# A change to a kernel

A Trainium2 kernel in raw Bass. Each change is traced through the code before it is run; then its result is given, and at the end why.

## The inputs

From the reference program:

~~~python
D_MODEL = 1024
BATCH = 1
SEQ = 256
DEPTH = 2
N_MIXERS = 2
N_MAMBA = (DEPTH + 1) // 2
N_MOBA = DEPTH // 2
SSM_EXPAND = 2
SSM_D_INNER = SSM_EXPAND * D_MODEL
SSM_HEAD_DIM = 64
SSM_HEADS = SSM_D_INNER // SSM_HEAD_DIM
SSM_GROUPS = 8
SSM_HEADS_PER_GROUP = SSM_HEADS // SSM_GROUPS
SSM_STATE = 128
SSM_CONV = 4
SSM_CHUNK = 256
SSM_CONV_DIM = SSM_D_INNER + 2 * SSM_GROUPS * SSM_STATE
SSM_IN_DIM = SSM_D_INNER + SSM_CONV_DIM + SSM_HEADS
ATTN_HEAD_DIM = 64
ATTN_HEADS = D_MODEL // ATTN_HEAD_DIM
MOBA_BLOCK = 256
MOBA_TOPK = 3
MOBA_Q_CHUNK = 16
ALIBI_MAX_BIAS = 8.0
D_FF = 2816
RMS_EPS = 1e-6
N_A_LAYERS = (DEPTH + 1) // 2
N_B_LAYERS = DEPTH // 2
Q_BLOCK = 128
SB_HEADS = 16
SB_HEAD_DIM = D_MODEL // SB_HEADS
DSA_HEADS = 16
DSA_LATENT = 128
DSA_V_DIM = D_MODEL // DSA_HEADS
IDX_HEADS = 8
IDX_DIM = 64
TOPK_MAX = 256
DSA_IN = DSA_HEADS * DSA_LATENT + DSA_LATENT + IDX_HEADS * IDX_DIM + IDX_DIM + IDX_HEADS
NUM_BUCKETS = 32
MAX_DISTANCE = 128
CONV_W = 3
def setup_inputs(seed=0):
    out = dict(first_inputs(seed))
    for name, value in second_inputs(seed + 1).items():
        if name != "x":
            out[name + "_2"] = value
    return out
def setup_inputs(seed=0):
    import zlib
    import numpy as np
    out = dict(_drawn_inputs(seed))
    spreads = {}
    factors = {'ssm_conv_b': 6.287,
     'ssm_d': 5.198,
     'ssm_norm_w': 3.286,
     'ada_b_2': 3.425,
     'norm_mix_2': 3.035,
     'norm_ffn_2': 2.69,
     'dsa_q_norm_2': 8.0,
     'dsa_k_norm_2': 8.0,
     'ffn_conv_b_2': 8.0}
    for name, (base, spread) in spreads.items():
        noise = np.random.default_rng([zlib.crc32(name.encode()), seed]).standard_normal(out[name].shape)
        drawn = base * np.exp(spread * noise) if base else spread * noise
        out[name] = __import__('jax').numpy.asarray(drawn.astype(out[name].dtype))
    for name, factor in factors.items():
        out[name] = (out[name] * factor).astype(out[name].dtype)
    return out
~~~

## The kernel

This version passes the check below. Parts that the changes do not touch are left out, as marked.

~~~python
from contextlib import ExitStack
import numpy as np
import concourse.bass as bass
from concourse import mybir
F32 = mybir.dt.float32
F32R = mybir.dt.float32r
BF16 = mybir.dt.bfloat16
ALU = mybir.AluOpType
ACT = mybir.ActivationFunctionType
AX = mybir.AxisListType
P = 128
T = 256
D = 1024
KT = D // P
DFF = 2816
HD = 64
NFB = DFF // 256
# ... lines 18 to 25 left out
RESCALED = 6
# ... lines 27 to 35 left out
STAGES = ["ffn", "mamba", "ffn", "ffn", "moba", "ffn", "sb", "cffn", "dsa", "cffn"]
NJOB = len(STAGES)
GROUP_HEADS = 4
GROUPS = {"ffn": NFB, "cffn": NFB, "mamba": 8, "moba": 4, "sb": 4, "dsa": 4}
NBLK = {"ffn": 3 * NFB, "cffn": 3 * NFB, "mamba": 32, "moba": 16, "sb": 16, "dsa": 15}
# ... lines 41 to 52 left out
PARAMS, NPARAM = offsets(PARAM_COLS)
# ... lines 54 to 57 left out
def constants():
# ... lines 59 to 74 left out
    put("fold", p % 32 == c % 32)
# ... lines 76 to 83 left out
    put("onehot", np.arange(32)[:, None] == bucket[None, :])
    return out
def score_bank(kind, i):
# ... lines 87 to 92 stand in the diff
        for q in range(16):
            out.append(("item", 16 * (job - 1) + q))
            if q == 1:
                out, held = out + held, []
        out += [("fold", (job, 0)), ("fold", (job, 1))]
        held = [("fold", (job, 2)), ("fold", (job, 3))]
# ... lines 99 to 105 left out
    for st in MODS_OF:
# ... lines 107 to 116 left out
class Plan:
    def __init__(self, stages):
# ... lines 119 to 123 left out
        for st, kind in enumerate(stages):
# ... lines 125 to 130 left out
            for st in range(len(stages)):
                self.base[name].setdefault(st, 0)
            self.base[name][len(stages)] = total[name]
# ... lines 134 to 143 stand in the diff
            out |= {"silu": g, "mul": g, "ahi": g, "alo": g}
        if kind == "cffn":
            out |= {"cid": 2 * g, "tap1": 2 * g, "tap2": 2 * g}
        if kind == "mamba":
# ... lines 148 to 151 left out
        if kind in ("moba", "sb", "dsa"):
            out |= {"sc": 4 * g, "qev": g, "lg": 4 * g, "ptp": 4 * g, "ptc": 4 * g, "pv": 2 * g,
                    "ahi": 2 * g, "alo": 2 * g}
        if kind in ("moba", "sb"):
            out |= {"kev": g, "vev": g}
        if kind in ("moba", "dsa"):
            out |= {"mx": 4 * g, "nm": 4 * g, "ex": 4 * g, "rc": 4 * g, "prs": 4 * g}
        if kind == "sb":
            out |= {"ab": 4 * g, "ea": 4 * g, "la": 4 * g, "lk": 4 * g, "prb": 4 * g, "arg": 4 * g}
        if kind == "dsa":
            out |= {"bm": g - 1, "qev2": g, "pre": 3, "wir": 1, "wic": 1, "wip": 1, "relp": 1, "wiv": 1, "relv": 1, "ix": 8, "rel": 8,
                    "isc": 10, "top": 32, "msk": 2, "ksq": 1, "kss": 1, "klr": 2, "gkq": 1, "kn": 1,
                    "ltp": 1, "ltc": 1, "qsq": 2 * g, "qss": g, "qlr": 2 * g, "ol": 2 * g, "olc": 2 * g, "wu": g}
        return out
class Steps:
    def __init__(self, eng, plan, sems):
        self.eng, self.plan, self.sems = eng, plan, sems
        self.trips = 1
    def loop(self, a, b):
        self.trips = b - a
        with self.eng.Fori(a, b) as i:
            yield i
        self.trips = 1
    def inc(self, name, ins):
        ins.then_inc(self.sems[name], 1)
        self.plan.tally[name] = self.plan.tally.get(name, 0) + self.trips
        return ins
    def wait(self, name, st, i=0, a=0, b=0):
        v = self.plan.base[name][st] + b + 1
        v = i * a + v if a else v
        if isinstance(v, int) and v <= 0:
            return
        self.eng.wait_ge(self.sems[name], v)
    def block(self, st, i=0, a=0, b=0):
        return self.plan.first[st] + b + i * a
def build(nc, weights, mods, params, consts, xin, out, stages=None):
    stages = stages or STAGES
    plan = Plan(stages)
    NST = len(stages)
    with ExitStack() as ctx:
        def sb(name, shape, dt=F32):
            return ctx.enter_context(nc.sbuf_tensor(name, shape, dt))
# ... lines 194 to 200 left out
        h_hi = sb("h_hi", [P, KT, T], F32R)
# ... lines 202 to 205 left out
        def h_lo(kk):
            return h_lo_rest[:, kk - 1, :] if kk else h_lo_first[:, :]
        work = sb("work", [P, KT * T])
        work3 = work[:, :].rearrange("p (k t) -> p k t", k=KT)
# ... lines 210 to 212 left out
        modv = sb("modv", [P, NJOB, 24])
# ... lines 214 to 220 left out
        rstd = sb("rstd", [P, T])
# ... lines 222 to 232 left out
        bank = [ctx.enter_context(nc.psum_tensor(f"bank{n}", [P, 512], F32)) for n in range(8)]
        scratch = nc.dram_tensor("scratch", (16, 384), F32, kind="Internal").ap()
        biases = nc.dram_tensor("biases", (P, 16, T), F32, kind="Internal").ap()
        def sem(name):
            return ctx.enter_context(nc.semaphore("s_" + name))
        sems = {n: sem(n) for n in list(plan.total) + ["blk", "whi", "wlo", "macc", "const", "cact", "xst", "late", "mo", "go", "gmods", "half", "half_lo", "part"]}
# ... lines 239 to 274 left out
        sqa = view(3840, 2, T)
# ... lines 276 to 287 left out
        S = work[:, 0:1536].rearrange("p (h c) -> p h c", h=4)
# ... lines 289 to 304 left out
        block = ctx.enter_context(nc.Block())
        @block.sync
        def _(eng):
            k = Steps(eng, plan, sems)
            for n in range(KT - 2):
                if n >= 4:
                    eng.wait_ge(sems["mo"], n - 3)
                eng.dma_start(first_mod[n % 4], mods[n][:, 0:2048]).then_inc(s_mo[n % 4], 16)
# ... lines 313 to 316 left out
            for n, (chunk, c) in enumerate(LATE_MODS):
                eng.wait_ge(sems["mo"], chunk - 3)
                eng.dma_start(first_mod[chunk % 4][:, c], mods[chunk][:, c]).then_inc(s_late_mod[n], 16)
# ... lines 320 to 328 left out
            def load_mod(q):
                if q < 16 * (NST - 1):
# ... lines 331 to 335 left out
                    if q in HELD and q % 4 < 2:
                        k.wait("fold", 2, b=2 + q % 4)
                    eng.dma_start(modw[q % 4], mods[KT + q // 2][:, half * 1536:(half + 1) * 1536]).then_inc(s_modw[q % 4], 16)
# ... lines 339 to 356 left out
            for m in range(KT):
                eng.wait_ge(sems["xup"], plan.base["xup"][NST - 1] + m + 1)
# ... lines 359 to 361 left out
        def _(eng):
            k = Steps(eng, plan, sems)
# ... lines 364 to 381 left out
            def gate_weights(rnd):
# ... lines 383 to 386 left out
                for n in range(4):
                    eng.dma_start(gatew[:, n, :], mods[4 * rnd + n][:, 2048:3072]).then_inc(s_gate, 16)
            def split(st, i=0, a=0, b=0):
                g = k.block(st, i, a, b + AHEAD)
                if g >= plan.nblk:
# ... lines 392 to 398 left out
                k.wait(name[0], st, i, a, b)
                return k.inc(name[1], eng.activation(out_, out_, ACT.Exp, scale=-0.5))
            def norm(st):
# ... lines 402 to 410 stand in the diff
                    if final:
                        k.inc("sq", eng.activation(sq2[:, m, :], x[:, m, :], ACT.Square, scale=par_("gfin", m, 1)))
                if st == 0:
                    first_split()
                k.wait("ss", st)
                if not final:
                    rs(rstd[:, :], bank[6][:, 0:T], 1.0 / D, eps_c, ("ln", "rstd"), st)
                else:
                    k.inc("ln", eng.activation(rstd[:, :], bank[6][:, 0:T], ACT.Ln, bias=eps_c, scale=1.0 / D))
                    k.wait("ln", st)
                    k.inc("ms2", eng.activation(rstd2, rstd[:, :], ACT.Exp, scale=-1.0))
                    k.inc("rstd", eng.activation(rstd[:, :], rstd[:, :], ACT.Exp, scale=-0.5))
                    k.wait("ms2", st, b=1)
                    rs(rstd2, rstd2, 1.0 / D, eps_c, ("ln", "rstd"), st, b=1)
                for m in range(KT):
                    k.wait("t", st, b=m)
                    k.inc("hhi", eng.activation(h_hi[:, m, :], work3[:, m, :], ACT.Identity,
                                                bias=modv[:, st, m:m + 1]))
# ... lines 429 to 431 left out
            def ffn(st):
                def gate(i, a, b):
                    split(st, i, a, b)
                    eng.wait_ge(sems["blk"], k.block(st, i, a, b) + 1)
# ... lines 436 to 442 left out
                def hi(i, a, b):
                    final = i == NFB - 1
                    if (a or b) and not final:
                        eng.wait_ge(sems["blk"], k.block(st, i, a, b) + 1)
# ... lines 447 to 460 left out
            def cffn(st):
# ... lines 462 to 472 left out
                def gate(i, a, b):
                    split(st, i, a, b)
                    eng.wait_ge(sems["blk"], k.block(st, i, a, b) + 1)
                    taps(i, 0)
                def up(i, a, b):
# ... lines 478 to 480 left out
                    eng.wait_ge(sems["blk"], k.block(st, i, a, b) + 1)
                    taps(i, 1)
                def hi(i, a, b):
                    final = i == NFB - 1
                    if (a or b) and not final:
                        eng.wait_ge(sems["blk"], k.block(st, i, a, b) + 1)
# ... lines 487 to 499 left out
            def done(st, i, a, b):
                eng.wait_ge(sems["blk"], k.block(st, i, a, b) + 1)
            def mamba(st):
# ... lines 503 to 573 left out
            def heads(st, kind):
# ... lines 575 to 601 left out
                def pt(i, h):
                    if h % 2 == 0:
                        k.wait("pv", st, i, 2, -2 + h // 2 - 1)
                    if kind == "sb":
                        k.wait("arg", st, i, 4, h - 4)
# ... lines 607 to 630 left out
                def body(i, a, b, more):
# ... lines 632 to 636 left out
                    if kind == "dsa":
                        k.wait("qev", st, i, 1, 0)
# ... lines 639 to 644 left out
                    if kind == "dsa":
                        evac("qev2", Q[:, 2:4, :], bank[5])
                        k.wait("qev2", st, i, 1, 0)
# ... lines 648 to 660 left out
                        k.wait("qss", st, i, 1, 0)
# ... lines 662 to 709 left out
            def sparse_front(st):
                two = dict(a=2)
# ... lines 712 to 750 left out
        def _(eng):
            k = Steps(eng, plan, sems)
# ... lines 753 to 767 left out
            def late_split(st, part):
                g, c = plan.first[st] + 1, (slice(0, 1536), slice(1536, 2048))[part]
                eng.wait_ge(sems["whi"], g + 1)
                eng.tensor_tensor(w_lo[g % NW][:, c], raw[g % NRAW][:, c], w_hi[g % NW][:, c],
                                  ALU.subtract).then_inc(sems[("part", "wlo")[part]], 1)
            def first_split(part):
                c = (slice(0, 1024), slice(1024, 2048))[part]
                eng.wait_ge(sems[("half", "whi")[part]], 1)
                eng.tensor_tensor(w_lo[0][:, c], raw[0][:, c], w_hi[0][:, c],
                                  ALU.subtract).then_inc(sems[("half_lo", "wlo")[part]], 1)
            def fold(j, n):
# ... lines 779 to 785 left out
                else:
                    k.wait("fold", j, b=n - 2)
                    k.inc("fold", eng.tensor_reduce(folded[j % 3][:, f],
                                                    flat.rearrange("p (b c) -> p b c", c=32), AX.X, ALU.add))
# ... lines 790 to 799 left out
            def item(q):
                m, c = macc[:, 1536 * (q % 2):1536 * (q % 2 + 1)], cact[:, KT + q // 2:KT + q // 2 + 1]
                eng.wait_ge(s_modw[q % 4], 16 * (q // 4) + 16)
                if q % 16 < 2:
                    if q < 2:
                        k.wait("mods", 0)
                    else:
                        k.wait("fold", q // 16, b=q % 2)
# ... lines 808 to 822 left out
            def first_gate_fold(n):
# ... lines 824 to 826 left out
                else:
                    eng.tensor_reduce(gfold, gtr.rearrange("p (b c) -> p b c", c=32), AX.X,
                                      ALU.add).then_inc(sems["go"], 1)
# ... lines 830 to 836 left out
            def modulation(st):
                k.wait("mods", st)
                mv = modv[:, st, :]
                if st:
                    ins = tiles(st, 0, 24, 0)
                else:
                    eng.wait_ge(s_head, 16)
                    ins = eng.tensor_tensor(mv[:, 0:16], bank[7][:, 0:16], par_("modb", 0, 16), ALU.add)
                ins.then_inc(sems["xst"], 1)
                eng.wait_ge(sems["xst"], 2 * st + 1)
                if st and stages[st] == "ffn":
                    eng.tensor_scalar(mv[:, 16:24], mv[:, 16:24], 0.5, None, ALU.mult)
                eng.tensor_scalar(gs[:, st, :], mv[:, 8:16], 1.0, None, ALU.add).then_inc(sems["xst"], 1)
                eng.wait_ge(sems["xst"], 2 * st + 2)
                k.inc("modv", eng.tensor_tensor(gs[:, st, :], gs[:, st, :], par_("g", 8 * st, 8), ALU.mult))
            def norm(st):
                final = st == RESCALED
                r = rstd[:, :]
                if not final:
                    k.wait("rstd", st)
                else:
# ... lines 858 to 860 left out
                    k.wait("rstd", st, b=1)
# ... lines 862 to 865 left out
                k.wait("modv", st)
# ... lines 867 to 872 left out
                for m in range(KT):
                    k.wait("hhi", st, b=m)
                    k.inc("hlo", eng.scalar_tensor_tensor(
                        out=h_lo(m), in0=work3[:, m, :], scalar=modv[:, st, m:m + 1],
                        in1=h_hi[:, m, :], op0=ALU.add, op1=ALU.subtract))
                if st:
                    late_split(st, 1)
                if final:
                    for m in range(KT):
                        k.inc("xfin", eng.scalar_tensor_tensor(
                            out=x[:, m, :], in0=x[:, m, :], scalar=par_("gfin", m, 1), in1=rstd[:, :],
# ... lines 884 to 886 left out
            def residual(st):
                if st == 0:
# ... lines 889 to 891 left out
                    eng.tensor_scalar(modv[:, 0, 16:24], modv[:, 0, 16:24], 0.5, None,
                                      ALU.mult).then_inc(sems["go"], 1)
                    eng.wait_ge(sems["go"], KT + 4)
                token = stages[st] == "mamba"
# ... lines 896 to 919 stand in the diff
                        half = bank[two[0] // 2][:, :].rearrange("p (a t) -> p a t", a=2)
                        k.inc("xr", eng.tensor_tensor(work3[:, two[0]:two[0] + 2, :], half,
                                                      r2.unsqueeze(1).to_broadcast([P, 2, T]), ALU.mult))
                        k.wait("xr", st, b=two[0] // 2)
                    for m in two:
# ... lines 925 to 931 stand in the diff
            def ffn(st):
                def gate(i, a, b):
                    split(st, i, a, b)
                def up(i, a, b):
                    split(st, i, a, b)
                    eng.wait_ge(sems["blk"], k.block(st, i, a, b) + 1)
# ... lines 938 to 941 left out
                def lo(i):
                    final = i == NFB - 1
                    k.wait("ahi", st, i, 1, 0)
# ... lines 945 to 950 stand in the diff
                up(0, 0, 1)
                lo(0)
                for n in range(1, NFB):
# ... lines 954 to 961 left out
            def cffn(st):
# ... lines 963 to 965 left out
                def taps(i, up):
                    b, dst = bank[5 if up else 4], cu if up else cg
                    k.wait("cid", st, i, 2, up)
                    for tap, name in ((1, "tap1"), (0, "tap2")):
# ... lines 970 to 972 left out
                        for m in range(2):
                            ins = eng.scalar_tensor_tensor(
                                out=dst[:, m, lag:T], in0=b[:, m * T:(m + 1) * T - lag],
                                scalar=cw(i, 22 * up + m, tap), in1=dst[:, m, lag:T], op0=ALU.mult, op1=ALU.add)
# ... lines 977 to 987 left out
                def lo(i):
                    final = i == NFB - 1
                    k.wait("ahi", st, i, 1, 0)
# ... lines 991 to 997 stand in the diff
                        split(st, i, a, b)
                        lo(i)
                gate(0, 0, 0)
                up(0, 0, 1)
                lo(0)
                for n in range(1, NFB):
# ... lines 1004 to 1009 left out
            def mamba(st):
                two = dict(a=2)
                k.inc("sq0", eng.memset(sqa, 0.0))
# ... lines 1013 to 1042 left out
                def cum():
# ... lines 1044 to 1049 left out
                    lo = slice(32, 64)
# ... lines 1051 to 1089 left out
                def lo(i):
# ... lines 1091 to 1150 left out
            def heads(st, kind):
# ... lines 1152 to 1195 left out
                def arg(i, h):
                    if kind == "sb":
                        k.wait("ptp", st, i, 4, h - 4)
                        k.inc("arg", eng.tensor_tensor(S[:, h, :], S[:, h, :], bank[7 - h % 2][:, 0:384], ALU.subtract))
# ... lines 1200 to 1204 left out
                def mask_bias(i):
# ... lines 1206 to 1208 left out
                    for c0, c1, bb in ((0, 128, 128), (128, 384, 0)):
                        ins = eng.tensor_tensor(masked[:, :, c0:c1], bias[:, :, bb:bb + c1 - c0],
                                                maskb[:, c0:c1].unsqueeze(1).to_broadcast([P, 4, c1 - c0]), ALU.add)
# ... lines 1212 to 1221 stand in the diff
                        if more:
                            out_lo(i, 0)
                            out_lo(i, 1)
                            if i < n - 1:
                                split(st, i, a, b + 2)
                    else:
                        split(st, i, a, b + 2)
                        if more:
                            out_lo(i, 0)
                            arg(i, 2)
                            arg(i, 3)
                            out_lo(i, 1)
                    softmax(i, 0)
                    for h in range(4):
# ... lines 1236 to 1239 left out
                        if h == 3 and kind == "sb" and i == n - 1:
                            arg(n, 0)
                        finish(i, h)
                    if kind == "moba" and more:
# ... lines 1244 to 1265 left out
            def sparse_front(st):
# ... lines 1267 to 1305 left out
                k.inc("msk", eng.tensor_tensor(maskb, isc, con_("causal"), ALU.add))
            programs = {"ffn": ffn, "cffn": cffn, "mamba": mamba, "moba": lambda st: heads(st, "moba"),
                        "sb": lambda st: heads(st, "sb"), "dsa": lambda st: heads(st, "dsa")}
            eng.wait_ge(sems["cact"], 1)
            for n in range(KT - 2):
# ... lines 1311 to 1313 left out
                else:
                    eng.wait_ge(sems["mo"], n)
                    ins = eng.scalar_tensor_tensor(out=macc[:, 0:2048], in0=first_mod[n % 4], scalar=cact[:, n:n + 1],
                                                   in1=macc[:, 0:2048], op0=ALU.mult, op1=ALU.add)
                ins.then_inc(sems["mo"], 1)
            for n, (chunk, cols) in enumerate(LATE_MODS):
                eng.wait_ge(s_late_mod[n], 16)
                eng.wait_ge(sems["mo"], KT - 2 + n)
                for c in (slice(512, 1024), slice(0, 512)) if n == 3 else (cols,):
                    eng.scalar_tensor_tensor(out=macc[:, c], in0=first_mod[chunk % 4][:, c],
                                             scalar=cact[:, chunk:chunk + 1], in1=macc[:, c],
                                             op0=ALU.mult, op1=ALU.add).then_inc(sems["mo"], 1)
            first_split(0)
            modulation(0)
# ... lines 1328 to 1336 stand in the diff
            def begin(st, i, a, b):
                if st == 0 and isinstance(i, int) and i == 0 and b == 0:
                    eng.wait_ge(sems["half_lo"], 1)
                elif st == 0 and isinstance(i, int) and i == 0 and b == 1:
                    eng.wait_ge(sems["whi"], k.block(0, b=1) + 1)
                elif st and isinstance(i, int) and i == 0 and b == 1:
                    eng.wait_ge(sems["part"], st)
                else:
                    eng.wait_ge(sems["wlo"], k.block(st, i, a, b) + 1)
                s = k.block(st, 0 if a % NW == 0 else i, a, b) % NW
# ... lines 1347 to 1351 left out
            def gemm(dst, st, i=0, a=0, b=0, tokens=False, first=False, between=None):
                hi, lo = [w.rearrange("p (k n) -> p k n", k=KT) for w in begin(st, i, a, b)]
                both = [(m, slice(m * P, (m + 1) * P), dst[:, m * T:(m + 1) * T]) for m in range(2)]
                if first:
                    for kk in range(KT):
                        k.wait("hhi", st, b=kk)
                        for m, part, d in both:
                            eng.matmul(d, hi[:, kk, part], h_hi[:, kk, :], start=kk == m == 0, stop=False,
# ... lines 1360 to 1363 left out
                    for kk in range(0 if st else KT):
                        if kk == 4:
                            eng.wait_ge(sems["wlo"], 1)
                        for m, part, d in both:
                            eng.matmul(d, lo[:, kk, part], h_hi[:, kk, :], start=False, stop=False,
                                       skip_group_check=True)
                    for kk in range(KT):
                        k.wait("hlo", st, b=kk)
                        for m, part, d in both:
                            mm = eng.matmul(d, hi[:, kk, part], h_lo(kk), start=False, stop=kk == KT - 1,
                                            skip_group_check=True)
                elif st == 0 and isinstance(i, int) and i == 0 and b == 1:
                    for kk in range(KT):
                        for m, part, d in both:
                            eng.matmul(d, hi[:, kk, part], h_lo(kk), start=kk == m == 0, stop=False,
                                       skip_group_check=True)
                            eng.matmul(d, hi[:, kk, part], h_hi[:, kk, :], start=False, stop=False,
                                       skip_group_check=True)
                    eng.wait_ge(sems["wlo"], k.block(0, b=1) + 1)
                    for kk in range(KT):
                        for m, part, d in both:
                            mm = eng.matmul(d, lo[:, kk, part], h_hi[:, kk, :], start=False, stop=kk == KT - 1,
                                            skip_group_check=True)
                else:
                    for m, part, d in both:
                        if m and between:
                            between()
# ... lines 1391 to 1397 stand in the diff
                                eng.matmul(d, hi[:, kk, part], h_lo(kk), start=True, stop=False)
                                eng.matmul(d, hi[:, kk, part], h_hi[:, kk, :], start=False, stop=False)
                                eng.matmul(d, lo[:, kk, part], h_hi[:, kk, :], start=False, stop=False)
                            else:
                                mm = three(d, hi[:, kk, part], lo[:, kk, part], h_hi[:, kk, :], h_lo(kk),
                                           kk == 0, kk == KT - 1)
                mm.then_inc(sems["blk"], 1)
            def gemm_out(st, i=0, a=0, b=0, ready=None, fresh=False):
                hi, lo = [w.rearrange("p (k n) -> p k n", k=2) for w in begin(st, i, a, b)]
                for kk in range(2):
                    ready(kk)
                    for m in range(KT):
                        part = slice(m * P, (m + 1) * P)
                        mm = three(acc(m), hi[:, kk, part], lo[:, kk, part], a_hi[:, kk, :], a_lo[:, kk, :],
                                   fresh and kk == m % 2 == 0, False, True)
                mm.then_inc(sems["blk"], 1)
            def first_modulation():
# ... lines 1415 to 1418 left out
                k.inc("mods", mm)
            def modulation(st):
                k.wait("fold", st, b=3)
                k.wait("modv", st - 1)
                k.inc("mods", eng.matmul(bank[7][:, 0:96], con_("fold"), folded[st % 3][:, 0:96], start=True, stop=True))
            def squares(st, pair):
                final = st == RESCALED
                for m in (2 * pair, 2 * pair + 1):
                    for r in range(2 if final else 1):
                        k.wait("sq", st, b=(2 * m + r) if final else m)
                        mm = eng.matmul(bank[6][:, r * T:(r + 1) * T], con_("ones"), (sq2 if r else work3)[:, m, :],
                                        start=m == r == 0, stop=m == KT - 1, skip_group_check=True)
                if pair == 3:
# ... lines 1432 to 1438 stand in the diff
                            m, b = what
                            k.wait("sqa", st, b=2 * b + r if kinds == 2 else b)
                        else:
                            m = what
                            k.wait("sq", st, b=2 * m + r if kinds == 2 else m)
                        mm = eng.matmul(bank[6][:, r * T:(r + 1) * T], con_("ones"), (sq2 if r else work3)[:, m, :],
                                        start=n == r == 0, stop=n == len(order) - 1, skip_group_check=True)
                k.inc("ss", mm)
            def fill(st):
                hi = begin(st, 0, 0, 0)[0].rearrange("p (k n) -> p k n", k=KT)
                for n in range(FILL.get(st, 14)):
                    eng.matmul(bank[5][:, 0:T], hi[:, n % KT, 0:P], hi[:, n % KT, :], start=True, stop=True)
            def norm(st):
                if st == 0:
                    for pair in range(4):
                        squares(0, pair)
                    for m in range(2):
                        eng.matmul(bank[5][:, 0:T], con_("ones"), work3[:, m, :], start=True, stop=True)
                    first_modulation()
            def ffn(st):
                kind = stages[st]
                free4, per4, free5, per5 = ("silu", 1, "mul", 1) if kind == "ffn" else ("tap2", 2, "tap2", 2)
# ... lines 1461 to 1475 left out
                for i in k.loop(2, NFB - 1):
                    gate(i, 3, -1)
                    up(i, 3, 0)
                    down(i, 3, 1)
# ... lines 1480 to 1485 stand in the diff
                hi, lo = [w.rearrange("p (k n) -> p k n", k=2) for w in begin(st, 0, 0, NBLK[stages[st]] - 1)]
                k.wait("alo", st, b=2 * GROUPS[stages[st]] - 2)
                for m in range(m0, m1):
                    part = slice(m * P, (m + 1) * P)
                    three(acc(m), hi[:, 0, part], lo[:, 0, part], a_hi[:, 0, :], a_lo[:, 0, :], False, False, True)
            def last(st, ready, early=0, token_squares=None):
                hi, lo = [w.rearrange("p (k n) -> p k n", k=2) for w in begin(st, 0, 0, NBLK[stages[st]] - 1)]
                ffn = stages[st] in ("ffn", "cffn")
                ahi, alo = (z_hi, z_lo) if ffn else (a_hi, a_lo)
                more = st + 1 < NST
                if st == 0:
                    eng.wait_ge(sems["const"], 1)
                    eng.wait_ge(sems["late"], 2)
# ... lines 1499 to 1519 stand in the diff
                    elif m == 7:
                        mm.then_inc(sems["blk"], 1)
                if more and not token:
                    summed_squares(st + 1)
                elif more:
# ... lines 1525 to 1529 left out
            def mamba(st):
                def timestep():
                    k.wait("rstd", st)
                    for kk in range(KT):
                        ws = slice(40 * kk, 40 * kk + 32)
                        mm = three(bank[6][0:32, 0:T], ws_hi[:, ws], ws_lo[:, ws], h_hi[:, kk, :], h_lo(kk),
# ... lines 1536 to 1612 left out
                n = GROUPS["mamba"]
# ... lines 1614 to 1618 left out
                def token_squares():
                    k.wait("yac", st, b=n - 1)
                    eng.matmul(bank[6][:, 0:T], ones, sqa[:, 0, :], start=True, stop=False)
                    k.inc("rs2p", eng.matmul(bank[6][:, 0:T], ones, sqa[:, 1, :], start=False, stop=True))
                k.wait("dec", st, b=4 * n - 1)
# ... lines 1624 to 1640 stand in the diff
                    elif kind == "sb":
# ... lines 1642 to 1651 stand in the diff
                        r, m = slice(HD * (h % 2), HD * (h % 2) + HD), h // 2
                        if kind == "moba":
                            eng.matmul(b[:, 0:P], Q[r, m, 0:P], KB[r, m, 0:P], start=True, stop=True)
                            mm = eng.matmul(b[:, P:384], Q[r, m, P:T], KB[r, m, :], start=True, stop=True)
                        elif kind == "sb":
                            eng.matmul(b[:, 0:T], KB[r, m, 0:P], Q[r, m, :], start=True, stop=True)
                            mm = eng.matmul(b[:, T:384], KB[r, m, P:T], Q[r, m, P:T], start=True, stop=True)
                        else:
                            if h == 3:
                                k.wait("qlr", st, i, 2, 1)
                            if i == 0:
                                k.wait("kn", st)
                            eng.matmul(b[:, 0:P], Q[:, h, 0:P], kn[:, 0:P], start=True, stop=False,
                                       skip_group_check=True)
                            mm = eng.matmul(b[:, P:384], Q[:, h, P:T], kn, start=False, stop=i > 0,
                                            skip_group_check=True)
                            if i == 0:
                                k.wait("msk", st, b=1)
                                mm = eng.matmul(b[:, 0:384], ident_b, maskb, start=False, stop=True,
                                                skip_group_check=True)
                        k.inc("sc", mm)
# ... lines 1673 to 1721 left out
                def body(i, a, b, more):
# ... lines 1723 to 1731 left out
                    if more:
                        k.wait("qev", st, i, 1, 0)
                        values(i, 0)
                        turn(i, 2)
                        turn(i, 3)
                    if kind == "dsa":
                        if more:
# ... lines 1739 to 1754 stand in the diff
                if kind == "dsa":
                    sparse_front(st)
                    body(0, 0, 3, False)
# ... lines 1758 to 1785 left out
                last(st, lambda: k.wait("alo", st, b=2 * n - 1), early=7 if kind == "dsa" else 4)
            def sparse_front(st):
                def index_scores(heads):
                    k.wait("pre", st, b=1 if heads[0] < 4 else 2)
# ... lines 1790 to 1796 left out
                k.wait("modv", st)
# ... lines 1798 to 1802 left out
                o, _ = PARAMS["relb"]
# ... lines 1804 to 1833 left out
def pack(inp):
# ... lines 1835 to 1849 left out
    def ffn(i, j):
# ... lines 1851 to 1856 left out
    def mamba():
# ... lines 1858 to 1878 left out
    mods = np.concatenate([f["mod_w"].reshape(6, D, 3 * D),
                           f["ada_w_2"].reshape(2, D, 2, 3 * D).transpose(0, 2, 1, 3).reshape(4, D, 3 * D)])
    mods = mods.reshape(NJOB * KT, P, 3 * D)
# ... lines 1882 to 1897 left out
    order = [t for g in range(8) for t in (2 * g, 2 * g + 1, 16 + g, 24 + g)]
# ... lines 1899 to 1921 left out
~~~

## The check

Each version is built for the chip and then run in the instruction-level simulator with its race detector on. The run must end, and the outputs must be finite and agree with the reference within bounds. A version can fail by a data race, a semaphore race, a deadlock, NaN or inf, wrong values, a read of memory that it has not written, or a refusal by the build. The simulator fills memory that was never written with NaN and refuses most reads of bytes that still belong to an earlier tile.

## Change 1, to the kernel above

~~~diff
--- before.py
+++ after.py
@@ -87,6 +87,12 @@
     if kind == "dsa":
         return 4, 6, 5, 7
     return (5, 6, 7, 4) if i else (4, 5, 6, 7)
+def out_order(st):
+    if st + 1 >= len(STAGES) or STAGES[st] == "mamba" or st + 1 == RESCALED:
+        return tuple(range(KT))
+    return 6, 0, 1, 2, 3, 4, 5, 7
+def six_first(st):
+    return out_order(st)[0] == 6
 def side_list(st):
     out, held = [], []
     for job in MODS_OF.get(st, ()):
@@ -134,10 +140,10 @@
         self.total = total
     def steps(self, st, kind):
         g = GROUPS[kind]
-        out = {"fold": 4 if st else 0, "mods": 1, "modv": 1, "pair": 3, "xup": 8, "sq": 8, "ss": 1, "ln": 1, "rstd": 1,
+        out = {"fold": 4 if st else 0, "mods": 1, "modv": 1, "pair": 4 if six_first(st) else 3, "xup": 8, "sq": 8, "ss": 1, "ln": 1, "rstd": 1,
                "t": 8, "hhi": 8, "hlo": 8, "ahi": 0, "alo": 0}
         if st and self.stages[st - 1] != "mamba":
-            out |= {"sqa": 4 if st == RESCALED else 3}
+            out |= {"sqa": 4 if st == RESCALED else 5}
         if st == RESCALED:
             out |= {"sq": 16, "ln": 2, "rstd": 2, "ms2": 4, "xfin": 8}
         if kind in ("ffn", "cffn"):
@@ -402,9 +408,9 @@
                 if st == 0 or stages[st - 1] in ("ffn", "cffn"):
                     eng.preload_act_table_set(EXP_LN)
                 final = st == RESCALED
-                for m in range(KT):
+                for n, m in enumerate(out_order(st - 1) if st else range(KT)):
                     if st:
-                        k.wait("xup", st - 1, b=m)
+                        k.wait("xup", st - 1, b=n)
                     elif m == 0:
                         eng.wait_ge(s_in, 16)
                     k.inc("sq", eng.activation(work3[:, m, :], x[:, m, :], ACT.Square))
@@ -896,24 +902,18 @@
                 if token:
                     k.wait("rs2", st, b=1)
                 nxt = st + 1
-                summed = nxt < NST and not token
                 final = nxt == RESCALED
                 def add_squares(m, other):
-                    for r in range(2 if final else 1):
-                        if other - m == 1:
-                            k.wait("sq", nxt, b=2 * other + r if final else other)
-                        else:
-                            k.wait("sqa", nxt, b=1)
+                    for r in range(2):
+                        k.wait("sq", nxt, b=2 * other + r)
                         s = sq2 if r else work3
                         k.inc("sqa", eng.tensor_tensor(s[:, m, :], s[:, m, :], s[:, other, :], ALU.add))
-                for two in ((0, 1), (2, 3), (4, 5), (6, 7)):
-                    if summed and two[0] == (6 if final else 4):
+                turns = ((6,), (0, 1), (2, 3), (4, 5), (7,)) if six_first(st) else ((0, 1), (2, 3), (4, 5), (6, 7))
+                for n, two in enumerate(turns):
+                    if final and two[0] == 6:
                         add_squares(0, 1)
-                    if summed and two[0] == 6 and not final:
-                        add_squares(2, 3)
-                        add_squares(0, 2)
-                    if two[0] < 6:
-                        k.wait("pair", st, b=two[0] // 2)
+                    if two[-1] < 7:
+                        k.wait("pair", st, b=n)
                     else:
                         eng.wait_ge(sems["blk"], plan.first[st] + NBLK[stages[st]])
                     if token:
@@ -925,7 +925,7 @@
                         k.inc("xup", eng.scalar_tensor_tensor(
                             out=x[:, m, :], in0=work3[:, m, :] if token else acc(m),
                             scalar=modv[:, st, 16 + m:17 + m], in1=x[:, m, :], op0=ALU.mult, op1=ALU.add))
-                if summed and final:
+                if final:
                     add_squares(2, 3)
                 if nxt < NST:
                     late_split(nxt, 0)
@@ -945,6 +945,8 @@
                     k.inc("alo", eng.tensor_tensor(z_lo if final else a_lo[:, :, :], act,
                                                    z_hi if final else a_hi[:, :, :], ALU.subtract))
                 def down(i, a, b):
+                    if i == NFB - 1 and st + 1 < NST:
+                        modulation(st + 1)
                     split(st, i, a, b)
                     lo(i)
                 gate(0, 0, 0)
@@ -991,7 +993,8 @@
                     k.inc("alo", eng.tensor_tensor(z_lo if final else a_lo[:, :, :], act,
                                                    z_hi if final else a_hi[:, :, :], ALU.subtract))
                 def down(i, a, b):
-                    if i == NFB - 1:
+                    if i == NFB - 1 and st + 1 < NST:
+                        modulation(st + 1)
                         lo(i)
                         split(st, i, a, b)
                     else:
@@ -1212,10 +1215,13 @@
                     k.inc("bm", ins)
                 def body(i, a, b, more):
                     split(st, i, a, b)
+                    if kind == "sb" and i == 1:
+                        arg(i, 0)
+                        arg(i, 1)
                     split(st, i, a, b + 1)
                     if kind == "dsa" and more:
                         mask_bias(i)
-                    if more:
+                    if kind == "sb" and i > 1:
                         arg(i, 0)
                         arg(i, 1)
                     if kind == "dsa":
@@ -1328,9 +1334,27 @@
             for st, kind in enumerate(stages):
                 norm(st)
                 programs[kind](st)
-                if st + 1 < NST and kind != "dsa":
+                if kind in ("mamba", "moba", "sb"):
                     modulation(st + 1)
                 residual(st)
+        @block.gpsimd
+        def _(eng):
+            k = Steps(eng, plan, sems)
+            def add(st, m, other):
+                k.inc("sqa", eng.tensor_tensor(work3[:, m, :], work3[:, m, :], work3[:, other, :], ALU.add))
+            for st in range(1, NST):
+                if six_first(st - 1):
+                    k.wait("sq", st, b=1)
+                    add(st, 0, 6)
+                    k.wait("sq", st, b=3)
+                    add(st, 1, 2)
+                    k.wait("sqa", st, b=1)
+                    add(st, 0, 1)
+                    k.wait("sqa", st, b=2)
+                    k.wait("sq", st, b=4)
+                    add(st, 0, 3)
+                    k.wait("sq", st, b=6)
+                    add(st, 4, 5)
         @block.tensor
         def _(eng):
             k = Steps(eng, plan, sems)
@@ -1391,7 +1415,11 @@
                         for kk in range(KT):
                             if m == 0 and kk == 6 and st and isinstance(i, int) and i == 0 and b == 1:
                                 eng.wait_ge(sems["wlo"], k.block(st, b=1) + 1)
-                            if tokens:
+                            if tokens and kk == 0:
+                                eng.matmul(d, h_lo(kk)[:, part], hi[:, kk, :], start=True, stop=False)
+                                eng.matmul(d, h_hi[:, kk, part], hi[:, kk, :], start=False, stop=False)
+                                eng.matmul(d, h_hi[:, kk, part], lo[:, kk, :], start=False, stop=False)
+                            elif tokens:
                                 mm = three(d, h_hi[:, kk, part], h_lo(kk)[:, part], hi[:, kk, :], lo[:, kk, :],
                                            kk == 0, kk == KT - 1)
                             elif kk == 0:
@@ -1432,7 +1460,7 @@
                     k.inc("ss", mm)
             def summed_squares(st):
                 kinds = 2 if st == RESCALED else 1
-                order = [(0, 0), (2, 1), 4, 5, 6, 7] if kinds == 2 else [4, 5, (0, 2), 6, 7]
+                order = [(0, 0), (2, 1), 4, 5, 6, 7] if kinds == 2 else [(0, 3), (4, 4), 7]
                 for n, what in enumerate(order):
                     for r in range(kinds):
                         if isinstance(what, tuple):
@@ -1480,6 +1508,8 @@
                 n = NFB - 1
                 gate(n, 3, -1)
                 up(n, 3, 0)
+                if st + 1 < NST:
+                    modulation(st + 1)
                 down(n, 3, 1)
                 last(st, lambda: k.wait("alo", st, b=n))
             def early_out(st, m0, m1):
@@ -1499,21 +1529,21 @@
                     eng.wait_ge(sems["go"], KT + 2)
                     eng.matmul(bank[7][:, 96:128], con_("fold"), gfold, start=True,
                                stop=True).then_inc(sems["gmods"], 1)
-                if more and not early:
+                if more and not early and not ffn:
                     modulation(st + 1)
                 if token_squares:
                     for n in range(14):
                         eng.matmul(bank[5][:, 0:T], hi[:, 0, 0:P], hi[:, 0, 0:T], start=True, stop=True)
                 ready()
                 token = stages[st] == "mamba"
-                for m in range(KT):
+                for m in out_order(st):
                     if m == 6 and more and token:
                         squares(st + 1, 0)
                     part = slice(m * P, (m + 1) * P)
                     for kk in range(1 if m < early else 0, 2):
                         mm = three(acc(m), hi[:, kk, part], lo[:, kk, part], ahi[:, kk, :], alo[:, kk, :],
                                    False, False, True)
-                    if m in (1, 3, 5):
+                    if m in (1, 3, 5) or m == 6 and six_first(st):
                         k.inc("pair", mm)
                         if m == 1 and token_squares:
                             token_squares()
@@ -1624,17 +1654,18 @@
                 last(st, lambda: k.wait("alo", st, b=n - 1), token_squares=token_squares)
             def heads(st, kind):
                 n = GROUPS[kind]
-                def query_squares(i):
+                def query_squares(i, heads=(0, 1, 2, 3)):
                     k.wait("ptc", st, i, 4, -2)
-                    for h in range(4):
+                    for h in heads:
                         if h % 2 == 0:
                             k.wait("qsq", st, i, 2, h // 2)
                         for tt in range(2):
                             q2 = qsq[h // 2][:, (h % 2) * T + tt * P:(h % 2) * T + (tt + 1) * P]
                             mm = eng.matmul(bank[7][:, 2 * h + tt:2 * h + tt + 1], q2, con_("ones")[:, 0:1],
                                             start=True, stop=True)
-                    k.inc("qss", mm)
-                def scores(i):
+                    if heads[-1] == 3:
+                        k.inc("qss", mm)
+                def scores(i, heads=(0, 1, 2, 3)):
                     free = {4: ("alo", 2, -1), 5: ("vev", 1, 0), 6: ("ptc", 4, -1), 7: ("ptc", 4, -2)}
                     if i == 0 and kind != "dsa":
                         free[5], free[6] = ("kev", 1, 0), ("vev", 1, 0)
@@ -1642,10 +1673,10 @@
                         free[6], free[7] = ("arg", 4, -1), ("arg", 4, -2)
                     if kind == "dsa":
                         free[4], free[5] = ("ol", 2, -1), ("alo", 2, -1)
-                    k.wait("qev" if kind != "dsa" else "qev2", st, i, 1, 0)
+                    k.wait("qev" if kind != "dsa" or heads == (0, 1) else "qev2", st, i, 1, 0)
                     if kind != "dsa":
                         k.wait("kev", st, i, 1, 0)
-                    for h in range(4):
+                    for h in heads:
                         to = score_bank(kind, i)[h]
                         b = bank[to]
                         k.wait(free[to][0], st, i, *free[to][1:])
@@ -1739,16 +1770,21 @@
                             k.wait("qev2", st, i, 1, 0)
                             lift(i, 0)
                             values(i, 1)
-                        query_squares(i)
-                        if more:
+                            query_squares(i)
                             lift(i, 1)
+                        else:
+                            query_squares(i, (0, 1))
+                            scores(i, (0, 1))
+                            query_squares(i, (2, 3))
+                            scores(i, (2, 3))
                     else:
                         if more:
                             k.wait("kev", st, i, 1, 0)
                         gemm(bank[5 if more else 6], st, i, a, b + 2, tokens=True)
                         if more:
                             values(i, 1)
-                    scores(i)
+                    if more or kind != "dsa":
+                        scores(i)
                     if more:
                         gemm_out(st, i, a, b + (2 if kind == "dsa" else 3),
                                  lambda kk: k.wait("alo", st, i, 2, kk - 2), i == 1)
~~~

### Trace

1. Hunks in order.
 - `out_order`, `six_first`: stage output order 6,0,1,2,3,4,5,7.
 - `steps`: `pair` 3 to 4, `sqa` 3 to 5.
 - Scalar `norm`: squares follow the order; waits on `xup`.
 - Vector `residual`: single turns for 6 and 7; sums of squares stay only for RESCALED.
 - Vector `ffn`/`cffn` `down`: `modulation(st + 1)` moves into the last group.
 - Vector `body`: `arg(1,0)`, `arg(1,1)` move ahead of a split.
 - Vector main loop: `modulation` only for mamba, moba, sb.
 - New gpsimd program: five adds on `work3`, `sqa`.
 - Tensor: token `gemm` at kk 0; `summed_squares` order; modulation in `ffn`; `last` order and `pair`; dsa `query_squares`/`scores` cut in halves (banks 4, 6, 5, 7).

2. Which stages change order? STAGES has mamba at 1 and RESCALED is 6. `six_first` is true for 0, 2, 3, 4, 6, 7, 8; false for 1, 5 and 9 (`st + 1 >= len(STAGES)`). The stages with `sqa` = 5 are 1, 3, 4, 5, 7, 8, 9, exactly one later than each true stage; stage 6 has 4; stage 2 follows mamba and has none. The gpsimd loop visits `six_first(st - 1)`, the same seven stages, five increments each.

3. `pair` for a true stage. Tensor increments at m = 6, 1, 3, 5 in the order 6,0,1,2,3,4,5,7: four, with `blk` at m == 7. Vector turns: n=0 (6,) waits pair 0; n=1 (0,1) waits the increment at m=1; n=2 that at m=3; n=3 that at m=5; (7,) has `two[-1]` = 7 and waits `blk`. For a false stage there are three increments at 1, 3, 5, and (6,7) waits `blk`. The counts agree with `steps`.

4. `xup` and `sq`. Vector increments `xup` as 6,0,1,2,3,4,5,7; scalar waits b=n along `out_order(st - 1)`, so the square of 6 waits for one, of 0 for two, of 7 for eight. Out of stages 1 and 5 the order is natural. The output store uses stage 9, natural also. No permuted reader is left with a natural index among the printed lines.

5. The gpsimd sums. `sq` b=1 means two squares, 6 and 0: `add(0,6)` is covered. b=3 means 6,0,1,2: `add(1,2)` covered. `sqa` b=1 needs both results before `add(0,1)`. `sqa` b=2 and `sq` b=4 (up to 3) precede `add(0,3)`. `sq` b=6 (up to 5) precedes `add(4,5)`. Tensor takes slice 0 at `sqa` b=3, slice 4 at b=4, slice 7 at `sq` b=7. Slice 0 holds 0+6+1+2+3, slice 4 holds 4+5; every square is counted once. Flags: start at n=0, stop at n=2.
   Can the fifth increment stand in for the fourth? Each Q7 core takes instructions in order and an instruction completes only when all eight are done, as the Trainium skill's GPSIMD page states, so `add(4,5)` cannot complete before `add(0,3)`. Dependent adds wait for `sqa` explicitly, and they read their own partitions.
   The operands are SBUF F32; no PSUM is touched, so gpsimd may run them. Overwriting of `work3` by `t` follows `rstd`, hence `ss`, hence all five adds.

6. `sqa` has two incrementing engines: gpsimd for most, vector for stage 6. Stage 5's five are consumed by tensor before `ss`, and the vector adds for stage 6 come after that stage's work. Stage 7's gpsimd adds wait for `sq` of stage 7. No wait can be met by the other engine's increment.

7. RESCALED: `add_squares` now always waits `2 * other + r` and runs twice, (0,1) before the (6,7) turn and (2,3) at the end: four increments in the order that `(0, 0)` and `(2, 1)` expect, with b = 0..3. It is called only under `final`. Closed.

8. PSUM in `last`. `fresh and kk == m % 2 == 0` and `bank[two[0] // 2]` put acc(6) and acc(7) together in bank 3. After pair 0, vector reads acc(6) while tensor goes on through 0 to 5 and then writes acc(7). Is that write ordered after the read? No wait stands between m=5 and m=7. The byte ranges are disjoint (columns 0:256 against 256:512), so it is no data race by address; but the Trainium skill's PSUM page makes simultaneous access to one bank and quadrant a collision whatever the columns. Between them lie six slices, at most two kk of three matmuls over 256 columns: about 36 × 107 ns, nearly 4 µs for an ffn stage. dsa has early=7, which leaves one kk for 0 to 5: 18 matmuls, near 2 µs. The vector read of 256 columns costs about 0.4 µs. It overlaps only if vector arrives microseconds late. In ffn stages the modulation was moved ahead of this point, which brings vector to the wait early; in moba and sb it stays before `residual`. A possible, not certain, conflict.

9. Modulation moved into ffn. Tensor: up(n), modulation (waits `fold` b=3 and `modv` of st), down(n). Vector: up(n), modulation (waits `mods`), then `lo(n)`. Tensor's down(n,3,1) is block 3n+1, group n-1, so it needs `alo` of n-1, issued before vector's modulation. No cycle through `alo`. Does a fold of st+1 come after the new vector position? The lines that place the side items are left out, so that cannot be closed from print. Stage 0: the later matmul to `bank[7][:, 96:128]` uses other columns than the 0:96 that vector reads, and about 48 matmuls lie between; the same timing question as step 8, with ample distance. Stage 9: `st + 1 < NST` is false on both engines, and its last split takes the else arm, past the end of the blocks.

10. Who runs modulation once each? ffn and cffn inside, both engines. Mamba: `last` with early 0 and not ffn on tensor; the vector main loop. moba, sb: vector main loop, tensor in left-out lines as before. dsa was excluded from the vector loop before and still is. Balanced.

11. Token gemm at kk 0: lo·hi with start, then hi·hi, then hi·lo; the same three products as `three`. `mm` is set at kk 1 to 7. Closed by `start=True` on the first product of each half.

12. `arg` in sb: i=1 moves before the second split, i>1 stays. The old condition `more` covered i≥1, as body 0 has nothing earlier. Each is executed once; `ptp` indices are unchanged.

13. dsa first group: `query_squares(0,(0,1))` fills bank 7 columns 0:4, no `qss`; `scores` 0,1 go to banks 4 and 6 after `qev`, whose Q slices are 0:2 by contrast with `Q[:, 2:4, :]` of `qev2`. Then columns 4:8 and one `qss`; scores 2,3 wait `qev2`, and head 3 waits `qlr` b=1 before overwriting bank 7. New: tensor waits `msk` before issuing `qss`. `msk` ends vector's `sparse_front`; a cycle would need it to depend on `qss`, and no printed line shows that. Earlier readers of bank 6 are in left-out lines; `kn` and `msk` b=1 are awaited ahead of that write. With `more`, the full calls remain and `scores(i)` runs once.

14. Weighing: counts, sums and indices close on every printed line. The riskiest new access is vector's acc(6) beside tensor's later acc(7) in bank 3; disjoint columns and six intervening output slices keep them apart in time, though no semaphore does. Second is the fold placement of step 9. The forecast is that the run completes with right values; the failure next in line would be a bank conflict.

Verdict before the run: it passes the check (chance of passing: 66 in 100).

### Result

The version failed with a data race.

~~~text
PsumBankConflict: PSUM bank conflict (core 0): PE WRITE(bank7) and the earlier DVE READ(bank7) both use PSUM bank 7, partitions 0-31, and nothing orders them: the earlier instruction is DVE instruction #134 and engine PE is only synchronized with DVE instructions through #132.
Prior Instruction I-3941 : DVE TensorTensor wait:S[s_mods]>=2 out=[dt.float32@modv_set+24:[[240, 32], [1, 24]]] in=[dt.float32@bank7_set:[[512, 32], [4, 24]], dt.float32@par_set+192:[[2378, 32], [1, 24]]] op=AluOpType.add 
Current Instruction I-7723 :  PE Matmult wait:S[s_go]>=10 out=[dt.float32@bank7_set+96:[[512, 128], [1, 32]]] in=[dt.float32@gfold_set:[[32, 128], [1, 32]], dt.float32@con_set+1436:[[1948, 128], [1, 128]]] start_tensor_calc=True stop_tensor_calc=True tile_size=(128, 128) tile_position=(0, 0)  update:S[s_gmods]++1
~~~

## Trying a fix

Step 9 found this pair: DVE I-3941 (#134) reads bank 7 for `modulation(1)`; PE I-7723 writes columns 96:128 after `s_go`>=10, and PE is synchronized with DVE only through #132. Distance is no order; a `modv` wait supplies it. Step 8's acc(6)/acc(7) pair in bank 3 likewise needs an `xup` wait.

~~~diff
--- before.py
+++ after.py
@@ -1528,4 +1528,6 @@
                     eng.wait_ge(sems["late"], 2)
                     eng.wait_ge(sems["go"], KT + 2)
+                    if more:
+                        k.wait("modv", 1)
                     eng.matmul(bank[7][:, 96:128], con_("fold"), gfold, start=True,
                                stop=True).then_inc(sems["gmods"], 1)
@@ -1538,4 +1540,6 @@
                 token = stages[st] == "mamba"
                 for m in out_order(st):
+                    if m == 7 and six_first(st):
+                        k.wait("xup", st)
                     if m == 6 and more and token:
                         squares(st + 1, 0)
~~~

`modv`>=2 follows vector's bank 7 read, and its `mods` was issued earlier by tensor, so no cycle forms. The first `xup` of a stage follows the read of acc(6), which needs only `pair` 0, issued before m=7. No count changes. What remains is a fold likely placed after the moved modulation in a later stage, which would deadlock, or another bank conflict in left-out lines. A pass is more likely than not. Chance of passing: 80 in 100.

The patched version passed the check.

The pass confirms that both waits together satisfy the detector without a deadlock; the version was not run on a chip. The first wait cures the reported race and keeps `modulation(1)` where the change moved it. The `xup` wait puts the same kind of order into bank 3, but no run tested it alone. Given up is tensor's freedom to run the gate matmul, or slice 7, beside vector's read. The fold that the forecast guessed at did not deadlock. In stage 0 vector's read of acc(6) needs more than `pair` 0: a printed line of `residual` first waits for `go` to reach `KT + 4`. The lines just before it are left out, so for that stage the absence of a cycle rests on the pass.

## Why change 1 failed

The deciding rule, on the Trainium skill's PSUM page, is that two engines must be kept apart by bank × quadrant, whatever the columns; only a semaphore does that here. Before the change `last` issued the gate matmul first and `modulation(1)` after it, so vector's read, which waits for `mods`, followed both tensor writes. The `alo` wait in `ready()` comes after the gate matmul and could not protect it.

On a chip a collision needs overlap in time. About 48 matmuls of `down` lie between, so harm is possible but not settled; not run.

The trace in hindsight. Step 9 named the pair and then closed it with "the same timing question as step 8, with ample distance". A count of matmuls is not an order. What was missing was the search for a semaphore: nothing printed ties `go` reaching `KT + 2` to the modulation read.

Step 8 found a second unordered pair, the read of acc(6) against the write of acc(7) in bank 3, and weighed it by nanoseconds. Its 36 and 18 matmuls recount correctly, but it left out the `early=4` case, which gives 24. The patched version waits there for the first `xup`; the failing version lacks that wait and likely would be refused there next, which no run shows. Step 14 then forecast a pass although it said that no semaphore keeps the pair apart.

To carry over. When a PSUM write or read is moved, list the accesses by other engines to the same bank and quadrant, before and after its new place and whatever their columns, and name the semaphore, or chain of semaphores, that orders each pair; distance in matmuls does not count as one.
